# A change to a kernel

A Trainium2 kernel in Tile. Each change is traced through the code before it is run; then its result is given, and at the end why.

## The inputs

From the reference program:

~~~python
D_MODEL = 1024
BATCH = 1
SEQ = 1024
DEPTH = 1
GRID_W = 64
CTX_LEN = 256
EPS = 1e-6
N_MOD = 6
D_RNN = 1024
RG_BLOCKS = 8
RG_BLOCK = D_RNN // RG_BLOCKS
CONV_W = 4
CONV_PAD_L = 2
RG_C = 8.0
MLA_HEADS = 8
QK_NOPE = 64
QK_ROPE = 32
V_HEAD = 64
Q_LORA = 256
KV_LORA = 128
ROPE_BASE = 10000.0
ATTN_SCALE = (QK_NOPE + QK_ROPE) ** -0.5
Q_BLOCK = 128
N_BRANCH = 2
N_EXPERTS = 16
CAPACITY_FACTOR = 2
D_EXPERT = 1024
SPLIT_POINTS = (D_RNN, 2 * D_RNN, 2 * D_RNN + Q_LORA, 2 * D_RNN + Q_LORA + KV_LORA, 2 * D_RNN + Q_LORA + KV_LORA + QK_ROPE)
D_IN = 2 * D_RNN + Q_LORA + KV_LORA + QK_ROPE + N_BRANCH * D_MODEL
kernel_name = "hybrid_rglru_mla_ecmoe_diffusion_layer"
~~~

The reference program's inputs, by name, type and shape:

~~~text
x: float32 [1, 1024, 1024]
c: float32 [1, 1024]
ctx: float32 [1, 256, 1024]
c_ctx: float32 [1024]
w_ada: float32 [1, 1024, 6144]
b_ada: float32 [1, 6144]
g_norm1: float32 [1, 1024]
g_norm2: float32 [1, 1024]
w_in: float32 [1, 1024, 4512]
conv_w: float32 [1, 4, 1024]
conv_b: float32 [1, 1024]
rg_wa: float32 [1, 2, 8, 128, 128]
rg_ba: float32 [1, 2, 1024]
rg_wx: float32 [1, 2, 8, 128, 128]
rg_bx: float32 [1, 2, 1024]
rg_lambda: float32 [1, 2, 1024]
w_rnn_out: float32 [1, 1024, 1024]
g_q_lora: float32 [1, 256]
w_uq: float32 [1, 256, 768]
g_kv_lora: float32 [1, 128]
w_uk: float32 [1, 128, 512]
w_uv: float32 [1, 128, 512]
g_q_nope: float32 [1, 64]
g_q_rope: float32 [1, 32]
g_k_nope: float32 [1, 64]
g_k_rope: float32 [1, 32]
w_mla_out: float32 [1, 512, 1024]
w_o: float32 [1, 1024, 1024]
w_router: float32 [1, 1024, 16]
w_e_gate: float32 [1, 16, 1024, 1024]
w_e_up: float32 [1, 16, 1024, 1024]
w_e_down: float32 [1, 16, 1024, 1024]
~~~

## The kernel

This version passes the check below. Parts that the changes do not touch are left out, as marked.

~~~python
from contextlib import ExitStack
import concourse.bass as bass
import concourse.tile as tile
from concourse import mybir
from concourse._compat import with_exitstack
import concourse._compat as _compat
def _warn_once_fixed(msg, *args, **kwargs):
    kwargs.pop("level", None)
    pass
_compat.warn_once_per_call_stack = _warn_once_fixed
_compat.log.warn_once_per_call_stack = _warn_once_fixed
try:
    import concourse.bass as _b
    _b.log.warn_once_per_call_stack = _warn_once_fixed
except Exception:
    pass
F32 = mybir.dt.float32
F32R = mybir.dt.float32r
I32 = mybir.dt.int32
U32 = mybir.dt.uint32
AF = mybir.ActivationFunctionType
OP = mybir.AluOpType
AX = mybir.AxisListType
P = 128
D = 1024
KD = D // P
SEQ = 1024
NT = SEQ // P
CTX = 256
NCT = CTX // P
TOK = CTX + SEQ
NKT = TOK // P
EPS = 1e-6
HEADS = 8
NOPE = 64
ROPE = 32
HR = ROPE // 2
QD = NOPE + ROPE
KA = QD + 1
VH = 64
QL = 256
KVL = 128
Z2 = QL + KVL + ROPE
SCALE = QD ** -0.5
NE = 16
CAP = 128
C_QKV = 2 * D
C_ZG = 2 * D + Z2
NEG = -3.0e38
PADL = 8
PADR = 120
FIRST = [("w", 0), ("w", 1), ("w", 2), ("w", 3), ("x", 0), ("w", 4), ("x", 1), ("w", 5), ("w", 6), ("w", 7), ("x", 2), ("x", 3)]
@with_exitstack
def layer_kernel(ctx: ExitStack, tc: tile.TileContext, I, rope_tab, out, dbg=None):
    nc = tc.nc
    PSUM = bass.MemoryType.PSUM
    DRAM = bass.MemoryType.DRAM
    def pool(name, **kw):
        return tc.tile_pool(name=name, bufs=1, reuse_waits="tile", **kw)
    x, w_in, w_ada = I["x"][0], I["w_in"][0], I["w_ada"][0]
    consts = ctx.enter_context(tc.tile_pool(name="consts", bufs=1))
    ctx.enter_context(tc.tile_pool(name="padl", bufs=1)).tile([P, PADL], F32, name="padl")
    ctx.enter_context(tc.tile_pool(name="padr", bufs=1, side="right")).tile([P, PADR], F32, name="padr")
    wst = ctx.enter_context(tc.tile_pool(name="wst", bufs=1))
    dram = ctx.enter_context(tc.tile_pool(name="scratch", bufs=1, space=DRAM))
    ps = {}
    def open_psum(name):
        if ps:
            ps["g"].__exit__(None, None, None)
        ps["g"] = pool(name, space=PSUM)
        ps["p"] = ps["g"].__enter__()
    open_psum("ps1")
    def pa(name="pa"):
        return ps["p"].tile([P, 1024], F32, name=name, tag="a", bufs=3)
    def pb(name="pb"):
        return ps["p"].tile([P, 512], F32, name=name, tag="b", bufs=2)
    def split(h, l, src):
        nc.scalar.copy(h, src)
        nc.vector.tensor_tensor(l, src, h.bitcast(F32), OP.subtract)
    def mm3(o, lh, ll, rh, rl, start, stop):
        nc.tensor.matmul(o, lh, rh, start=start, stop=False)
        nc.tensor.matmul(o, lh, rl, start=False, stop=False)
        nc.tensor.matmul(o, ll, rh, start=False, stop=stop)
    def wsplit(src, shape, rt="wr", ht="wh", lt="wl", rb=4, hb=3, lb=3, pl=None, rpl=None):
        pl = pl or wst
        raw = (rpl or pl).tile([P] + shape, F32, name=rt, tag=rt, bufs=rb)
        nc.sync.dma_start(raw, src)
        h = pl.tile([P] + shape, F32R, name=ht, tag=ht, bufs=hb)
        l = pl.tile([P] + shape, F32R, name=lt, tag=lt, bufs=lb)
        split(h, l, raw)
        return h, l
    def krows(w, c0, n):
        return w[:, c0:c0 + n].rearrange("(k p) n -> p k n", p=P)
    def bcast(ap, n):
        return bass.AP(tensor=ap.tensor, offset=ap.offset, ap=[[0, P], [1, n]])
    q_d = dram.tile([HEADS, P, NT, KA], F32, name="q_d")
    k_d = dram.tile([HEADS, P, NKT, KA], F32, name="k_d")
    v_d = dram.tile([HEADS, P, NKT, VH], F32, name="v_d")
    ge_d = dram.tile([KD, P, SEQ], F32, name="ge_d")
    s0_d = dram.tile([KD, P, SEQ], F32, name="s0_d")
    s1_d = dram.tile([KD, P, SEQ], F32, name="s1_d")
    rn_d = dram.tile([KD, P, SEQ], F32, name="rn_d")
    h2_d = dram.tile([SEQ, D], F32, name="h2_d")
    mod_d = dram.tile([4, D], F32, name="mod_d")
    p1c = pool("p1")
    p1 = p1c.__enter__()
    jp = p1.tile([P, P], I32, name="jp")
    nc.gpsimd.iota(jp, pattern=[[1, P]], base=0, channel_multiplier=-1)
    ident = consts.tile([P, P], F32, name="ident")
    nc.vector.tensor_scalar(ident, jp, 0.0, None, op0=OP.is_equal)
    ones = consts.tile([P, 1], F32, name="ones")
    nc.vector.memset(ones, 1.0)
    eps = consts.tile([P, 2], F32, name="eps")
    nc.vector.memset(eps[:, 0:1], EPS)
    nc.vector.memset(eps[:, 1:2], -0.5)
    def rsqrt(ap, shape):
        h = eps[:, 1:2].to_broadcast(shape) if len(shape) == 2 else eps[:, 1:2, None].to_broadcast(shape)
        nc.gpsimd.tensor_tensor(ap, ap, h, OP.pow)
    invn = consts.tile([P, 22], F32, name="invn")
# ... lines 120 to 122 left out
    invq = consts.tile([P, 2, HEADS], F32, name="invq")
    nc.vector.memset(invq[:, 0], 1.0 / (NOPE * SCALE * SCALE))
    nc.vector.memset(invq[:, 1], 1.0 / (ROPE * SCALE * SCALE))
    crow = p1.tile([16, P], F32, name="crow")
    nc.sync.dma_start(crow[0:8, :], I["c"].rearrange("o (k p) -> (o k) p", p=P))
    nc.sync.dma_start(crow[8:16, :], I["c_ctx"].rearrange("(k p) -> k p", p=P))
    warm = pb("warm")
    for _ in range(14):
        nc.tensor.matmul(warm[:, 0:P], ident, ident, start=True, stop=True)
    cp = pb("cp")
    nc.tensor.transpose(cp[:, 0:16], crow, ident[0:16, 0:16])
    sc = consts.tile([P, KD, 2], F32, name="sc")
    nc.scalar.activation(sc.rearrange("p k w -> p w k"), cp[:, 0:16].rearrange("p (w k) -> p w k", w=2), AF.Silu)
    xnp = tc.tile_pool(name="xnp", bufs=1, side="right")
    xn_pool = xnp.__enter__()
    xh = xn_pool.tile([P, KD, TOK], F32R, name="xh")
    xl = xn_pool.tile([P, KD, TOK], F32R, name="xl")
    groups = [(1, [(x, i) for i in range(0, 4)], CTX), (1, [(x, i) for i in range(4, 8)], CTX + 512),
              (0, [(I["ctx"][0], i) for i in range(NCT)], 0)]
    XT, SS = {}, {}
    def load_x(g, js=None):
        if g not in XT:
            SS[g] = p1.tile([P, 8], F32, name="ss", bufs=3)
            XT[g] = []
        for j in js or range(len(groups[g][1])):
            src, i = groups[g][1][j]
            xt = p1.tile([P, D], F32, name="xt", bufs=10)
            nc.sync.dma_start(xt, src[i * P:(i + 1) * P, :])
            XT[g].append(xt)
    def stat_x(g, js=None):
        ss = SS[g]
        js = js or list(range(len(XT[g])))
        for j in js:
            junk = p1.tile([P, D], F32, name="junk", bufs=2)
            if g == 0 or j % 2 == 0:
                nc.scalar.activation(junk, XT[g][j], AF.Square, scale=D ** -0.5, accum_out=ss[:, j:j + 1])
            else:
                nc.vector.scalar_tensor_tensor(junk, XT[g][j], 1.0 / D, XT[g][j], op0=OP.mult, op1=OP.mult,
                                               accum_out=ss[:, j:j + 1])
# ... lines 162 to 164 left out
        for j in js:
            nc.vector.tensor_scalar(XT[g][j], XT[g][j], ss[:, j:j + 1], None, op0=OP.mult)
    modp = [pa("modp") for _ in range(2)]
    macs = p1.tile([P, 2, 512], F32, name="macs")
    def mod_in(k):
        wa = []
        for m in range(2):
            wa.append(p1.tile([P, D], F32, name="wa", tag="wa", bufs=NWA))
# ... lines 173 to 176 left out
        for w in range(2):
            if k == 0:
                nc.vector.tensor_scalar(macs[:, w], wa[1][:, 512:], sc[:, k, w:w + 1], None, op0=OP.mult)
            else:
                nc.vector.scalar_tensor_tensor(macs[:, w], wa[1][:, 512:], sc[:, k, w:w + 1], macs[:, w],
                                               op0=OP.mult, op1=OP.add)
    NWA = 6
    for kind, k in FIRST:
        if kind == "w":
            mod_in(k)
        else:
            load_x(0, [k])
            stat_x(0, [k])
    rows = p1.tile([120, P], F32, name="rows")
    r0 = 0
    RO = {}
    for nm, ap, n in (("g1", I["g_norm1"].rearrange("o (k p) -> (o k) p", p=P), 8),
# ... lines 194 to 202 left out
        r0 += n
    colp = pb("colp")
    nc.tensor.transpose(colp[:, :120], rows, ident[0:120, 0:120])
    colv = consts.tile([P, 120], F32, name="colv")
    nc.vector.tensor_copy(colv, colp[:, :120])
    def col(nm, j, n=1):
        return colv[:, RO[nm] + j:RO[nm] + j + n]
    mo = consts.tile([P, 16, 2], F32, name="mo")
    mrow = [p1.tile([2, D], F32, name="mrow", tag="wa", bufs=NWA) for _ in range(2)]
    for n in range(2):
        nc.scalar.copy(mrow[0][:, n * 512:(n + 1) * 512], modp[0][0:2, n * 512:(n + 1) * 512])
    nc.vector.tensor_copy(mrow[1][:, 0:512], modp[1][0:2, 0:512])
    modc = pb("modc")
    modv = modc[:, 0:32].rearrange("p (d w) -> p d w", w=2)
    for m in range(2):
        for k in range(KD):
            if m == 0 or k < 4:
                nc.tensor.transpose(modv[:, m * KD + k, :], mrow[m][:, k * P:(k + 1) * P], ident[0:2, 0:2])
            else:
                for w in range(2):
                    nc.tensor.matmul(modv[:, m * KD + k, w:w + 1], macs[:, w, (k - 4) * P:(k - 3) * P], ones, start=True, stop=True)
    nc.vector.tensor_tensor(mo, modv, col("bada", 0, 16)[:, :, None].to_broadcast([P, 16, 2]), OP.add)
    A1 = consts.tile([P, KD, 2], F32, name="A1")
# ... lines 226 to 229 left out
    def norm_x(g, ks=range(KD)):
        lat, tiles, off = groups[g]
        w, n = (0 if lat else 1), len(tiles)
        for k in ks:
            pt = pb("pt")
            for j in range(n):
                nc.tensor.transpose(pt[:, j * P:(j + 1) * P], XT[g][j][:, k * P:(k + 1) * P], ident)
            t = p1.tile([P, 512], F32, name="t", bufs=3)
            nc.scalar.activation(t[:, :n * P], pt[:, :n * P], AF.Identity, scale=A1[:, k, w:w + 1], bias=B1[:, k, w:w + 1])
            h = xh[:, k, off:off + n * P]
            nc.vector.tensor_copy(h, t[:, :n * P])
            nc.vector.tensor_tensor(xl[:, k, off:off + n * P], t[:, :n * P], h.bitcast(F32), OP.subtract)
    LT = slice(CTX, TOK)
    items = [(krows(w_in, D + b * P, P), [KD, P]) for b in range(KD)]
    def gate_item(b):
        return ("g", b), [2, 2, P]
    sig_jobs = [(w, b) for b in range(KD) for w in range(2)]
    sig_plan = [1, 1, 1, 2, 1, 1, 2, 3]
    n_early = len(sig_jobs) - sum(sig_plan)
    def sig_item(w, b):
        return krows(w_in, C_ZG + w * D + b * P, P), [KD, P]
    items += [sig_item(*j) for j in sig_jobs[:n_early]]
    items.append((krows(w_in, 0, P), [KD, P]))
# ... lines 253 to 261 left out
    ahead = []
    taken = [0]
    def fetch():
        n = taken[0]
        while len(ahead) < min(n + 1, len(items)):
            src, shape = items[len(ahead)]
            raw = wst.tile([P] + shape, F32, name="wr", tag="wr", bufs=4)
            if isinstance(src, tuple):
                nc.sync.dma_start(raw[:, 0], I["rg_wa"][0, :, src[1]].rearrange("d i j -> i d j"))
                nc.sync.dma_start(raw[:, 1], I["rg_wx"][0, :, src[1]].rearrange("d i j -> i d j"))
            else:
                nc.sync.dma_start(raw, src)
            h = wst.tile([P] + shape, F32R, name="wh", tag="wh", bufs=3)
            l = wst.tile([P] + shape, F32R, name="wl", tag="wl", bufs=3)
            if len(ahead) < NFIRST:
                nc.scalar.copy(h, raw)
                nc.gpsimd.tensor_tensor(l, raw, h.bitcast(F32), OP.subtract)
            else:
                split(h, l, raw)
            ahead.append((h, l))
    def nextw(shape):
        n = taken[0]
        assert items[n][1] == shape, (items[n], shape)
        taken[0] = n + LOOK
        fetch()
        taken[0] = n + 1
        return ahead[n]
    LOOK = 2
    NFIRST = 3
    MP2, N2 = 1, 0
    def zhalf(dst, h, l, n, ks=range(KD)):
        sl = slice(CTX + n * 512, CTX + (n + 1) * 512)
        for k in ks:
            mm3(dst[:, n * 512:(n + 1) * 512], h[:, k, :], l[:, k, :], xh[:, k, sl], xl[:, k, sl], k == 0, k == KD - 1)
    def zblock(dst, ctx_dst=None):
        h, l = nextw([KD, P])
        for n in range(2):
            zhalf(dst, h, l, n)
        if ctx_dst is not None:
            for k in range(KD):
                mm3(ctx_dst, h[:, k, :], l[:, k, :], xh[:, k, 0:CTX], xl[:, k, 0:CTX], k == 0, k == KD - 1)
    taken[0] = NFIRST - 1
    fetch()
    taken[0] = 0
    load_x(1)
    load_x(2)
    first = []
    LOOK = 1
    for j in range(NFIRST):
        h, l = nextw([KD, P])
        first.append((pa("z1"), h, l))
    for k in range(KD):
        norm_x(0, [k])
        for j in range(2):
            zhalf(*first[j], 0, [k])
    stat_x(1)
    zhalf(*first[2], 0)
    norm_x(1)
    stat_x(2)
    norm_x(2)
    LOOK = 2
    p1c.__exit__(None, None, None)
    steps = list(range(4 * KD))
    cur_pool = []
    def mpool():
        return cur_pool[-1]
    macc = {}
    def mod_step(j):
        m, k = divmod(j, KD)
        if k == 0:
            macc[m] = mpool().tile([P, D], F32, name="acc", bufs=1)
            nc.gpsimd.memset(macc[m], 0.0)
            nc.sync.dma_start(macc[m][0:1, :], I["b_ada"][:, (2 + m) * D:(3 + m) * D])
        acc = macc[m]
        raw = wst.tile([P, D], F32, name="wr", tag="wr", bufs=4)
        nc.sync.dma_start(raw, w_ada[k * P:(k + 1) * P, (2 + m) * D:(3 + m) * D])
        nc.vector.scalar_tensor_tensor(acc, raw, sc[:, k, 0:1], acc, op0=OP.mult, op1=OP.add)
        if k == KD - 1:
            row = mpool().tile([1, D], F32, name="g", tag="sg", bufs=1)
            mp = pa("mp")
            for n in range(2):
                sl = slice(n * 512, (n + 1) * 512)
                nc.tensor.matmul(mp[0:1, sl], ones, acc[:, sl], start=True, stop=True)
            nc.scalar.copy(row, mp[0:1, :])
            nc.sync.dma_start(mod_d[m:m + 1, :], row)
    with pool("p2") as p2:
        wqh = p2.tile([P, KD, Z2], F32R, name="wqh")
        wql = p2.tile([P, KD, Z2], F32R, name="wql")
        for j in range(4):
            raw = wst.tile([P, 2, Z2], F32, name="wr", tag="wr", bufs=4)
            nc.sync.dma_start(raw, w_in[2 * j * P:(2 * j + 2) * P, C_QKV:C_QKV + Z2].rearrange("(k p) n -> p k n", p=P))
            split(wqh[:, 2 * j:2 * j + 2], wql[:, 2 * j:2 * j + 2], raw)
        uq = [p2.tile([P, 2, HEADS * QD], F32R, name=f"uq{j}") for j in range(2)]
        for j in range(2):
            raw = wst.tile([P, HEADS * QD], F32, name="wr", tag="wr", bufs=4)
            nc.sync.dma_start(raw, I["w_uq"][0, j * P:(j + 1) * P, :])
            split(uq[0][:, j], uq[1][:, j], raw)
        ukv = [p2.tile([P, 2, 512], F32R, name=f"ukv{j}") for j in range(2)]
        raw = wst.tile([P, 2, 512], F32, name="wr", tag="wr", bufs=4)
# ... lines 361 to 363 left out
        gl = p2.tile([P, Z2], F32, name="gl")
# ... lines 365 to 367 left out
        p2.tile([P, 136], F32, name="pad2")
        gq = p2.tile([P, QD], F32, name="gq")
        nc.sync.dma_start(gq[:, 0:NOPE], bcast(I["g_q_nope"], NOPE))
        nc.sync.dma_start(gq[:, NOPE:QD], bcast(I["g_q_rope"], ROPE))
        gk = p2.tile([P, NOPE], F32, name="gk")
        nc.sync.dma_start(gk, bcast(I["g_k_nope"], NOPE))
        rt = p2.tile([P, NT, 2, HR], F32, name="rt")
        nc.sync.dma_start(rt, rope_tab.rearrange("(t p) w r -> p t w r", p=P))
        def rope(dst1, dst2, x1, x2, cs, sn, shape):
            tmp = p2.tile([P, 2, HEADS, HR], F32, name="rtmp", bufs=1)
            a, b = (tmp[:, j] if len(shape) == 3 else tmp[:, j, 0] for j in range(2))
            nc.vector.tensor_tensor(a, x1, sn, OP.mult)
            nc.vector.tensor_tensor(b, x2, sn, OP.mult)
            nc.vector.tensor_tensor(dst1, x1, cs, OP.mult)
            nc.vector.tensor_tensor(dst1, dst1, b, OP.subtract)
            nc.vector.tensor_tensor(dst2, x2, cs, OP.mult)
            nc.vector.tensor_tensor(dst2, dst2, a, OP.add)
        def zq(i):
            lat = i >= NCT
            c0 = 0 if lat else QL
            zp = pb("zq")
            for k in range(KD):
                mm3(zp[:, c0:Z2], xh[:, k, i * P:(i + 1) * P], xl[:, k, i * P:(i + 1) * P],
                    wqh[:, k, c0:], wql[:, k, c0:], k == 0, k == KD - 1)
            st = p2.tile([P, 40], F32, name="st", bufs=3)
            sq = p2.tile([P, HEADS * QD], F32, name="sq", bufs=1)
            segs = [(0, 0, QL), (1, QL, KVL), (2, QL + KVL, ROPE)][0 if lat else 1:]
            for j, o, n in segs:
                nc.scalar.activation(sq[:, 0:n], zp[:, o:o + n], AF.Square, accum_out=st[:, j:j + 1])
# ... lines 397 to 400 left out
            zn = p2.tile([P, Z2], F32, name="zn", bufs=2)
            for j, o, n in segs:
                nc.vector.scalar_tensor_tensor(zn[:, o:o + n], zp[:, o:o + n], st[:, j:j + 1], gl[:, o:o + n],
                                               op0=OP.mult, op1=OP.mult)
            return zn, st
        def qkv(i, zn, st, then):
            lat = i >= NCT
            t = i - NCT
            tp = pb("tp")
            m0 = 0 if lat else 2
            for m in range(m0, 3):
                nc.tensor.transpose(tp[:, m * P:(m + 1) * P], zn[:, m * P:(m + 1) * P], ident)
            zh = p2.tile([P, 3, P], F32R, name="zh", bufs=1)
            zl = p2.tile([P, 3, P], F32R, name="zl", bufs=1)
            split(zh[:, m0:3], zl[:, m0:3], tp[:, m0 * P:3 * P].rearrange("p (m t) -> p m t", t=P))
            nzp = then()
            sq = p2.tile([P, HEADS * QD], F32, name="sq", bufs=1)
            kv = pa("kv")
            for j in range(2):
                mm3(kv[:, j * 512:(j + 1) * 512], zh[:, 2], zl[:, 2], ukv[0][:, j], ukv[1][:, j], True, True)
# ... lines 421 to 425 left out
            kf = p2.tile([P, HEADS, KA], F32, name="kf", bufs=2)
# ... lines 427 to 431 left out
            if lat:
                kr = p2.tile([P, ROPE], F32, name="kr", bufs=2)
# ... lines 434 to 437 left out
            vf = p2.tile([P, 512], F32, name="vf", bufs=1)
            nc.scalar.copy(vf, kv[:, 512:1024])
            nc.sync.dma_start(v_d[:, :, i, :].rearrange("h p d -> p h d"), vf.rearrange("p (h d) -> p h d", d=VH))
            if not lat:
                return nzp
            qp = pa("qp")
            for n in range(2):
                for k in range(2):
# ... lines 446 to 448 left out
            sq2 = p2.tile([P, HEADS * QD], F32, name="sq", bufs=1)
# ... lines 450 to 456 left out
            qf = p2.tile([P, HEADS, KA], F32, name="qf", bufs=2)
# ... lines 458 to 466 left out
            qr = p2.tile([P, HEADS, ROPE], F32, name="qr", bufs=1)
# ... lines 468 to 472 left out
            nc.sync.dma_start(q_d[:, :, t, :].rearrange("h p d -> p h d"), qf)
            return nzp
        def fill_block(dst, fn, zz=None):
            if zz is None:
                zz = pa("z1")
                zblock(zz)
            g = p2.tile([P, SEQ], F32, name="g", tag="sg", bufs=1)
            nc.scalar.activation(g, zz, fn)
            nc.sync.dma_start(dst, g)
        cur_pool.append(p2)
        order = list(range(NCT, NKT)) + list(range(NCT))
        fill = [(ge_d[b], AF.Gelu_apprx_tanh) for b in range(KD)]
        fill += [((s0_d, s1_d)[w][b], AF.Sigmoid) for w, b in sig_jobs[:n_early]]
        zhalf(*first[0], 1)
        zp = zq(order[0])
        for f in first[1:]:
            zhalf(*f, 1)
        for zz, _, _ in first:
            fill_block(*fill.pop(0), zz)
        for j, i in enumerate(order):
            zp = qkv(i, *zp, lambda: zq(order[j + 1]) if j + 1 < len(order) else None)
            if fill:
                fill_block(*fill.pop(0))
            for _ in range(MP2):
                if steps and steps[0] < N2:
                    mod_step(steps.pop(0))
    p3c = pool("p3")
    p3 = p3c.__enter__()
    if True:
        p4c = None
        def sig_block(dst, mid=None):
            zz = pa("zg")
            zblock(zz)
            if mid:
                mid()
            if p4c:
                sg = wst.tile([P, SEQ], F32, name="wr", tag="wr", bufs=4)
            else:
                sg = p3.tile([P, SEQ], F32, name="sg", tag="sg", bufs=1)
            nc.scalar.activation(sg, zz, AF.Sigmoid)
            nc.sync.dma_start(dst, sg)
        def conv_part(b):
            zc, zz = pb("z0c"), pa("z0")
            zblock(zz, zc[:, 0:CTX])
            xr = p3.tile([P, TOK], F32, name="xr", bufs=2)
            for o, src, n in ((0, zc, CTX), (CTX, zz, SEQ)):
                nc.scalar.activation(xr[:, o:o + n], src[:, 0:n], AF.Identity, scale=col("cw", 16 + b), bias=col("cb", b))
                for k in (0, 1, 3):
                    lo, hi = max(0, 2 - k), min(n, n + 2 - k)
                    nc.vector.scalar_tensor_tensor(xr[:, o + lo:o + hi], src[:, lo + k - 2:hi + k - 2], col("cw", 8 * k + b),
                                                   xr[:, o + lo:o + hi], op0=OP.mult, op1=OP.add)
            xrh = p3.tile([P, TOK], F32R, name="xrh", bufs=2)
            xrl = p3.tile([P, TOK], F32R, name="xrl", bufs=2)
            return xr, xrh, xrl
        def lru_part(b, xr, xrh, xrl):
            gh, gl_ = nextw([2, 2, P])
            gates = []
            for d in range(2):
                for g, bn in ((0, "ba"), (1, "bx")):
                    gc, gz = pb("gc"), pa("gz")
                    for n in range(2):
                        sl = slice(CTX + n * 512, CTX + (n + 1) * 512)
                        mm3(gz[:, n * 512:(n + 1) * 512], gh[:, g, d], gl_[:, g, d], xrh[:, sl], xrl[:, sl], True, True)
                    mm3(gc[:, 0:CTX], gh[:, g, d], gl_[:, g, d], xrh[:, 0:CTX], xrl[:, 0:CTX], True, True)
                    r = p3.tile([P, TOK], F32, name=("r", "i")[g], bufs=2)
                    bias = col(bn, d * 8 + b)
                    nc.scalar.activation(r[:, CTX:], gz, AF.Sigmoid, bias=bias)
                    nc.scalar.activation(r[:, 0:CTX], gc[:, 0:CTX], AF.Sigmoid, bias=bias)
                    gates.append(r)
            av, vv = [], []
            for d in range(2):
                v = p3.tile([P, TOK], F32, name="vv", bufs=2)
                nc.scalar.activation(v, gates[2 * d], AF.Tanh, scale=p8[:, d * 8 + b:d * 8 + b + 1])
                vv.append(v)
            for d in range(2):
                r, gi = gates[2 * d:2 * d + 2]
                a = p3.tile([P, TOK], F32, name="av", bufs=2)
                nc.scalar.activation(a, r, AF.Exp, scale=m8[:, d * 8 + b:d * 8 + b + 1])
                nc.vector.tensor_tensor(r, a, a, OP.mult)
                nc.vector.scalar_tensor_tensor(vv[d], r, 1.0, vv[d], op0=OP.add, op1=OP.mult)
                nc.gpsimd.tensor_tensor(gi, gi, xr, OP.mult)
                av.append(a)
            def rest():
                for d in range(2):
                    r, gi = gates[2 * d:2 * d + 2]
                    a, v = av[d], vv[d]
                    nc.scalar.activation(v, v, AF.Sqrt)
                    nc.vector.tensor_tensor(gi, gi, v, OP.mult)
                    if d == 0:
                        nc.vector.tensor_tensor_scan(r, a, gi, 0.0, OP.mult, OP.add)
                    else:
                        nc.vector.tensor_tensor_scan(r[:, 0:CTX][:, ::-1], a[:, 0:CTX][:, ::-1], gi[:, 0:CTX][:, ::-1],
                                                     0.0, OP.mult, OP.add)
                        nc.vector.tensor_tensor_scan(r[:, LT][:, ::-1], a[:, LT][:, ::-1], gi[:, LT][:, ::-1],
                                                     r[:, 0:1], OP.mult, OP.add)
                hf, hb = gates[0], gates[2]
                ge = p3.tile([P, SEQ], F32, name="ge", bufs=1)
                nc.sync.dma_start(ge, ge_d[b])
                nc.vector.tensor_tensor(hf[:, LT], hf[:, LT], hb[:, LT], OP.add)
                nc.vector.tensor_tensor(ge, ge, hf[:, LT], OP.mult)
                nc.sync.dma_start(rn_d[b], ge)
            return rest
        rh, rl = [], []
        def load_rn(n=None):
            for k in range(len(rh), n or min(len(rh) + 2, KD - 1)):
                t = wst.tile([P, SEQ], F32, name="wr", tag="wr", bufs=4)
                nc.sync.dma_start(t, rn_d[k])
                rh.append(p4.tile([P, SEQ], F32R, name=f"rh{k}"))
                rl.append(p4.tile([P, SEQ], F32R, name=f"rl{k}"))
                split(rh[k], rl[k], t)
        jobs = sig_jobs[n_early:]
        cur_pool.append(p3)
        with tc.manual_schedule(engines={mybir.EngineType.Activation}):
            nxt = conv_part(0)
            sp = consts.tile([P, 8, 16], F32, name="sp")
            lam = col("lam", 0, 16)
            nlam, mag, z, s, s2, p_, p8, m8 = (sp[:, j] for j in range(8))
            nc.vector.tensor_scalar(nlam, lam, -1.0, None, op0=OP.mult)
            nc.vector.tensor_tensor(mag, lam, nlam, OP.max)
# ... lines 592 to 603 left out
            nc.vector.tensor_scalar(m8, p_, -8.0, None, op0=OP.mult)
            split(nxt[1], nxt[2], nxt[0])
            for b in range(KD):
                cur = nxt
                if b + 1 < KD:
                    nxt = conv_part(b + 1)
                rest = lru_part(b, *cur)
                if b + 1 < KD:
                    split(nxt[1], nxt[2], nxt[0])
                for n in range(sig_plan[b]):
                    w, bb = jobs.pop(0)
                    if b == KD - 1 and n == 1:
                        assert not steps
                        p3c.__exit__(None, None, None)
                        p4c = pool("p4")
                        p4 = p4c.__enter__()
                    sig_block((s0_d, s1_d)[w][bb], rest if n == 0 else load_rn if b == KD - 1 else None)
                    for _ in range(4):
                        if steps:
                            mod_step(steps.pop(0))
            load_rn(KD)
    xnp.__exit__(None, None, None)
    wr = consts.tile([P, KD, NE], F32, name="wrt")
    nc.sync.dma_start(wr, krows(I["w_router"][0], 0, NE))
    mrow = p4.tile([16, P], F32, name="mrow2")
    nc.sync.dma_start(mrow, mod_d[1:3, :].rearrange("m (k p) -> (m k) p", p=P))
    mc_p = pb("mc")
    nc.tensor.transpose(mc_p[:, 0:16], mrow, ident[0:16, 0:16])
    mc = p4.tile([P, 2, KD], F32, name="mc")
    nc.vector.tensor_copy(mc, mc_p[:, 0:16].rearrange("p (m k) -> p m k", m=2))
    nc.vector.scalar_tensor_tensor(mc[:, 1], mc[:, 1], 1.0, col("g2", 0, 8), op0=OP.add, op1=OP.mult)
    lb_p = pb("lb")
    for k in range(KD):
        nc.tensor.matmul(lb_p[:, 0:NE], mc[:, 0, k:k + 1].to_broadcast([P, P]), wr[:, k, :], start=(k == 0), stop=(k == KD - 1))
    lb = consts.tile([P, NE], F32, name="lb")
# ... lines 639 to 643 left out
    for e in range(2):
        for nm, val in (("h", 1.0), ("l", 0.0)):
            v = p5.tile([P, NKT, P], F32R, name=f"v{nm}{e}")
            vt[nm, e] = v
            o = slice(VH, P) if e == 0 else slice(0, VH)
            nc.vector.tensor_scalar(v[:, :, o], ident[:, None, 0:VH].to_broadcast([P, NKT, VH]), 0.0, val,
                                    op0=OP.mult, op1=OP.add)
    QT, dn, PR = {}, {}, {}
    FULL = (0, 5)
    vf = []
    for e in range(2):
        v = p5.tile([P, len(FULL), P], F32, name=f"vf{e}")
        nc.gpsimd.memset(v[:, :, slice(VH, P) if e == 0 else slice(0, VH)], 1.0)
        vf.append(v)
    pmt = ["b"]
    def pm1(name):
        return ps["p"].tile([P, 512], F32, name=name, tag=pmt[0], bufs=2 if pmt[0] == "b" else 3)
    def load_head(h):
        kraw = p5.tile([P, 1024], F32, name="kraw", bufs=2)[:, 0:NKT * KA].rearrange("p (t d) -> p t d", d=KA)
        nc.sync.dma_start(kraw, k_d[h])
        qraw = p5.tile([P, 896], F32, name="qraw", bufs=2)[:, 0:NT * KA].rearrange("p (t d) -> p t d", d=KA)
        nc.sync.dma_start(qraw, q_d[h])
        vraw = p5.tile([P, NKT, VH], F32, name="vraw", bufs=2)
        nc.sync.dma_start(vraw, v_d[h])
        PR[h] = (qraw, kraw, vraw)
    def head_ops(h):
        e = h % 2
        qraw, kraw, vraw = PR.pop(h)
        qh = p5.tile([KA, SEQ], F32R, name="qh", bufs=2)
        ql = p5.tile([KA, SEQ], F32R, name="ql", bufs=2)
        kh = p5.tile([KA, TOK], F32R, name="kh", bufs=2)
        kl = p5.tile([KA, TOK], F32R, name="kl", bufs=2)
        mx = p5.tile([P, 64], F32, name="mx", bufs=2)[:, 0:4 * NT].rearrange("p (g t) -> p g t", t=NT)
        QT[h] = (qh, ql, kh, kl, mx)
        o = slice(0, VH) if e == 0 else slice(VH, P)
        def tr(src, n0, n1, dh, dl):
            def f():
                tp = pm1("qkt")
                for t in range(n0, n1):
                    nc.tensor.transpose(tp[0:KA, (t - n0) * P:(t - n0 + 1) * P], src[:, t, :], ident)
                split(dh[:, n0 * P:n1 * P], dl[:, n0 * P:n1 * P], tp[0:KA, 0:(n1 - n0) * P])
            return f
        def tv():
            nc.scalar.copy(vt["h", e][:, :, o], vraw)
            nc.gpsimd.tensor_tensor(vt["l", e][:, :, o], vraw, vt["h", e][:, :, o].bitcast(F32), OP.subtract)
            for n, kt in enumerate(FULL):
                nc.gpsimd.tensor_copy(vf[e][:, n, o], vraw[:, kt, :])
        def pmx(t, g):
            def f():
                pm = pm1("pm")
                nc.tensor.matmul(pm[:, 0:320], qh[:, t * P:(t + 1) * P], kh[:, g * 320:(g + 1) * 320],
                                 start=True, stop=True)
                nc.vector.tensor_reduce(mx[:, g, t:t + 1], pm[:, 0:320], axis=AX.X, op=OP.max)
            return f
        def fin(n):
            def f():
                tt = slice(4 * n, 4 * n + 4)
                nc.vector.tensor_tensor(mx[:, 0:2, tt], mx[:, 0:2, tt], mx[:, 2:4, tt], OP.max)
                nc.vector.tensor_tensor(mx[:, 0, tt], mx[:, 0, tt], mx[:, 1, tt], OP.max)
                mr = pm1("mr")
                for t in range(4):
                    nc.tensor.transpose(mr[0:1, t * P:(t + 1) * P], mx[:, 0, 4 * n + t:4 * n + t + 1], ident)
                nc.scalar.activation(qh[0:1, n * 512:(n + 1) * 512], mr[0:1, :], AF.Copy, scale=-1.0)
            return f
        slots = [[] for _ in range(4 * NKT)]
        k03, q03, k47, k89, q47 = (tr(*a) for a in ((kraw, 0, 4, kh, kl), (qraw, 0, 4, qh, ql), (kraw, 4, 8, kh, kl),
# ... lines 710 to 715 left out
        slots[36].append(fin(1))
        return slots
    load_head(0)
    load_head(1)
    pre = [f for fs in head_ops(0) for f in fs]
    for b in range(KD):
        h, l = nextw([KD, P])
        po = pa("ro")
        for k in range(KD):
            for n in range(2):
                sl = slice(n * 512, (n + 1) * 512)
                mm3(po[:, sl], h[:, k], l[:, k], rh[k][:, sl], rl[k][:, sl], k == 0, k == KD - 1)
        sg = p4.tile([P, SEQ], F32, name="s0", bufs=1)
        nc.sync.dma_start(sg, s0_d[b])
        nc.vector.tensor_tensor(sg, po, sg, OP.mult)
        nc.sync.dma_start(s0_d[b], sg)
        for _ in range(len(pre) if b == KD - 1 else max(0, 7 * (b - 1))):
            if pre:
                pre.pop(0)()
    p4c.__exit__(None, None, None)
    atp = pool("atp")
    at_pool = atp.__enter__()
    ath = at_pool.tile([P, 4, SEQ], F32R, name="ath")
    atl = at_pool.tile([P, 4, SEQ], F32R, name="atl")
    p6ac = pool("p6a")
    p6a = p6ac.__enter__()
    with pool("p5a") as p5a:
        def scores(h, kt, side=None):
            qh, ql, kh, kl, _ = QT[h]
            ks = slice(kt * P, (kt + 1) * P)
            pr = p5a.tile([P, SEQ], F32, name="pr", bufs=3)
            for n in range(2):
                if side:
                    side(n)
                sp_ = ps["p"].tile([P, 512], F32, name="s", bufs=3)
# ... lines 751 to 753 left out
            if kt in FULL:
                return pr, None
            ph = p5a.tile([P, SEQ], F32R, name="ph", bufs=2)
            pl = p5a.tile([P, SEQ], F32R, name="pl", bufs=2)
            split(ph, pl, pr)
            return ph, pl
        def finish(h, po):
            e, j = h % 2, h // 2
            if e == 0:
                dn["n"] = p5a.tile([P, SEQ], F32, name="num", bufs=1)
                dn["d"] = p5a.tile([P, SEQ], F32, name="den", bufs=1)
            num, den = dn["n"], dn["d"]
            no, do = (slice(0, VH), slice(VH, P)) if e == 0 else (slice(VH, P), slice(0, VH))
            for n in range(2):
                sl = slice(n * 512, (n + 1) * 512)
# ... lines 769 to 774 left out
        def norm_step():
            j, num, den, sl = norm.pop(0)
            nc.vector.reciprocal(den[:, sl], den[:, sl])
            nc.gpsimd.tensor_tensor(num[:, sl], num[:, sl], den[:, sl], OP.mult)
            split(ath[:, j, sl], atl[:, j, sl], num[:, sl])
        open_psum("ps5")
        pmt[0] = "pm"
        steps = [(h, kt) for h in range(HEADS) for kt in range(NKT)]
        with tc.manual_schedule(engines={mybir.EngineType.PE}):
            nxt = scores(0, 0)
            for i, (h, kt) in enumerate(steps):
                ph, pl = nxt
                if kt == 0:
                    po = [ps["p"].tile([P, 512], F32, name="po", bufs=2) for _ in range(2)]
                    ops = head_ops(h + 1) if h + 1 < HEADS else [[]] * (4 * NKT)
                    if h + 2 < HEADS:
                        load_head(h + 2)
                def side(n):
                    for f in ops[4 * kt + n]:
                        f()
                if i + 1 < len(steps):
                    nxt = scores(*steps[i + 1], side)
                else:
                    side(0)
                    side(1)
                for n in range(2):
                    side(2 + n)
                    sl = slice(n * 512, (n + 1) * 512)
                    if pl is None:
                        nc.tensor.matmul(po[n], vf[h % 2][:, FULL.index(kt)], ph[:, sl], start=kt == 0, stop=kt == NKT - 1)
                    else:
                        mm3(po[n], vt["h", h % 2][:, kt], vt["l", h % 2][:, kt], ph[:, sl], pl[:, sl], kt == 0, kt == NKT - 1)
                if norm and kt > 1:
# ... lines 808 to 818 left out
    NME, NMA, NWR = 12, 18, 4
    xring, raws, used = [], [], [0]
    def load_raw():
# ... lines 822 to 824 left out
        if m < NME:
            pl, tg, nb = xring[0]
        elif m < NME + 2 or m >= NME + NMA + 2:
            pl, tg, nb = wst, "wr", 4
        else:
            pl, tg, nb = xring[1]
        raw = pl.tile([P, D], F32, name=tg, tag=tg, bufs=nb)
# ... lines 832 to 834 left out
    def split_raw():
        n = len(pairs)
        while len(raws) <= n:
            load_raw()
        h = wst.tile([P, D], F32R, name="wh", tag="wh", bufs=3)
        l = wst.tile([P, D], F32R, name="wl", tag="wl", bufs=3)
        split(h, l, raws[n])
        pairs.append((h, l))
    open_psum("ps6")
    aff = consts.tile([P, 4, 2, NE], F32, name="aff")
    with pool("p6b", side="right") as p6b, pool("p6", side="right") as p6:
        def merged():
            return [p6.tile([P, KD, 512], F32R, name=nm, tag=nm, bufs=1) for nm in ("mh", "ml")]
        mh, ml = merged()
        bc = {}
        for m in range(3):
            bc[m] = p6.tile([P, D], F32, name=f"bc{m}")
            nc.sync.dma_start(bc[m], bcast(mod_d[m], D))
        g2b = p6.tile([P, D], F32, name="h2", bufs=2)
        nc.sync.dma_start(g2b, bcast(I["g_norm2"], D))
        nc.vector.scalar_tensor_tensor(bc[2], bc[2], 1.0, g2b, op0=OP.add, op1=OP.mult)
        for hf in range(2):
# ... lines 857 to 859 left out
            for bb in range(KD // 2):
                h, l = nextw([4, 2 * P])
                po = pa("mo")
                for u in range(2):
                    ws = slice(u * P, (u + 1) * P)
                    for k in range(4):
                        mm3(po[:, u * 512:(u + 1) * 512], h[:, k, ws], l[:, k, ws], ath[:, k, ts], atl[:, k, ts], k == 0, k == 3)
                for u in range(2):
                    b = 2 * bb + u
                    a0 = p6a.tile([P, 512], F32, name="a0", bufs=4)
                    nc.sync.dma_start(a0, s0_d[b][:, ts])
                    s1 = p6a.tile([P, 512], F32, name="s1", bufs=4)
                    nc.sync.dma_start(s1, s1_d[b][:, ts])
                    nc.vector.tensor_tensor(s1, po[:, u * 512:(u + 1) * 512], s1, OP.mult)
                    nc.vector.tensor_tensor(s1, s1, a0, OP.add)
                    split(mh[:, b], ml[:, b], s1)
            if hf == 1:
                p6ac.__exit__(None, None, None)
                atp.__exit__(None, None, None)
                p7e = tc.tile_pool(name="p7e", bufs=1, reuse_waits="tile")
# ... lines 880 to 883 left out
            for n in range(2):
# ... lines 885 to 891 left out
                if n == 0:
                    lg = pa("lg")
                for t in range(4):
                    tt = hf * 4 + t
                    po = pb("xo")
                    for k in range(KD):
                        h, l = wo[k // 2]
                        mm3(po, mh[:, k, t * P:(t + 1) * P], ml[:, k, t * P:(t + 1) * P], h[:, k % 2], l[:, k % 2],
                            k == 0, k == KD - 1)
                    if n == 0:
                        xx = p6.tile([P, D], F32, name="xx", bufs=4)
                        nc.sync.dma_start(xx, x[tt * P:(tt + 1) * P, :])
                        xt.append(xx)
                        stt.append(consts.tile([P, 8], F32, name="st6", bufs=5))
                    xx, st = xt[t], stt[t]
                    tmp = p6.tile([P, 512], F32, name="xtmp", bufs=2)
                    nc.vector.tensor_tensor(tmp, po, bc[0][:, ns], OP.mult)
                    nc.vector.tensor_tensor(xx[:, ns], xx[:, ns], tmp, OP.add)
                    tp = pa("xnt")
                    for k in range(4):
                        nc.tensor.transpose(tp[:, k * P:(k + 1) * P], xx[:, n * 512 + k * P:n * 512 + (k + 1) * P], ident)
                    xnt = p6.tile([P, 512], F32, name="xnt", bufs=2)
# ... lines 914 to 932 left out
                    h2 = p6.tile([P, D], F32, name="h2", bufs=2)
# ... lines 934 to 937 left out
    gcol = consts.tile([P, NE], F32, name="gcol")
    icol = consts.tile([P, NE], I32, name="icol")
    with pool("p7a", side="right") as p7a, pool("p7", side="right") as p7:
        xring.append((p7a, "ma", NMA))
        bc5 = p7.tile([P, D], F32, name="bc5")
        nc.sync.dma_start(bc5, bcast(mod_d[3], D))
        VT = ("hdh", "hdl", "y", "silu")
        ap_ = pb("affT")
        for c in range(4):
            nc.tensor.transpose(ap_[0:32, c * P:(c + 1) * P], aff[:, c].rearrange("p h e -> p (h e)"), ident)
        Vs = [p7.tile([32, 512], F32, name=f"V{j}", tag=VT[j], bufs=1) for j in range(3)]
        vals = p7.tile([32, CAP], F32, name="vals")
        idx = p7.tile([32, CAP], U32, name="idx")
        pk = p7.tile([32, 4, CAP], F32, name="pk", tag=VT[3], bufs=1)
        sl4 = p7.tile([P, 4, 32], F32, name="sl4")
        V = Vs[0]
        nc.vector.tensor_copy(V, ap_[0:32, :])
        for r in range(CAP // 8):
            v8 = vals[:, 8 * r:8 * r + 8]
            nc.vector.max(v8, V)
            W = V
            if r + 1 < CAP // 8:
                V2 = Vs[(r + 1) % 3]
                nc.vector.match_replace(V2, v8, V, NEG)
                V = V2
# ... lines 963 to 967 left out
        nc.vector.tensor_copy(pk[:, 3], idx[:, ::-1])
        sp4 = pb("sel")
        for j in range(4):
            nc.tensor.transpose(sp4[:, j * 32:(j + 1) * 32], pk[:, j], ident[0:32, 0:32])
# ... lines 972 to 974 left out
        msk = consts.tile([P, NE], F32, name="msk")
# ... lines 976 to 980 left out
        XR, XG, G, H, HT = {}, {}, {}, {}, {}
        out_rows = out[0]
        def wk(nm, e, k):
            assert worder[used[0]] == (nm, e, k)
            used[0] += 1
            while len(pairs) < used[0]:
                split_raw()
            return pairs[used[0] - 1]
        def tsplit(src, nm):
            nb = 2 if nm == "xg" else 1
            hh = p7.tile([P, KD, P], F32R, name=nm + "h", tag=nm + "h", bufs=nb)
            ll = p7.tile([P, KD, P], F32R, name=nm + "l", tag=nm + "l", bufs=nb)
            for n in range(2):
                tp = pb(nm + "t")
                for k in range(4):
                    kk = 4 * n + k
                    nc.tensor.transpose(tp[:, k * P:(k + 1) * P], src[:, kk * P:(kk + 1) * P], ident)
                split(hh[:, 4 * n:4 * n + 4], ll[:, 4 * n:4 * n + 4], tp.rearrange("p (k t) -> p k t", t=P))
            return hh, ll
        def gather(e):
            XR[e] = xg = p7.tile([P, D], F32, name="xg", tag="xg", bufs=1)
            nc.gpsimd.indirect_dma_start(out=xg, out_offset=None, in_=h2_d,
                                         in_offset=bass.IndirectOffsetOnAxis(ap=icol[:, e:e + 1], axis=0))
        def proj(nm, e, op_, mid=None, km=KD - 2):
            po = pa(nm)
            for k in range(KD):
                if k == km and mid:
                    mid()
                h, l = wk(nm, e, k)
                for n in range(2):
                    sl = slice(n * 512, (n + 1) * 512)
                    mm3(po[:, sl], op_[0][:, k], op_[1][:, k], h[:, sl], l[:, sl], k == 0, k == KD - 1)
            return po
        def split_xg(e):
            XG[e] = tsplit(XR.pop(e), "xg")
        def split_hid(e):
            HT[e] = tsplit(H.pop(e), "hd")
        def gate(e):
            po = proj("w_e_gate", e, XG[e], (lambda: split_hid(e - 1)) if e else None)
            s = p7.tile([P, D], F32, name="silu", tag="silu", bufs=1)
            nc.scalar.activation(s, po, AF.Silu)
            G[e] = s
        def up(e):
            po = proj("w_e_up", e, XG[e], (lambda: split_xg(e + 1)) if e + 1 < NE else None)
            hid = G.pop(e)
            nc.vector.tensor_tensor(hid, po, hid, OP.mult)
            H[e] = hid
        def down(e):
            if e + 1 == NE:
                split_hid(e)
            po = proj("w_e_down", e, HT.pop(e))
            y = p7.tile([P, D], F32, name="y", tag="y", bufs=1)
            nc.vector.scalar_tensor_tensor(y, po, gcol[:, e:e + 1], bc5, op0=OP.mult, op1=OP.mult)
            nc.gpsimd.indirect_dma_start(out=out_rows, out_offset=bass.IndirectOffsetOnAxis(ap=icol[:, e:e + 1], axis=0),
                                         in_=y, in_offset=None, compute_op=OP.add)
# ... lines 1036 to 1047 left out
_INS = ["x", "c", "ctx", "c_ctx", "w_ada", "b_ada", "g_norm1", "g_norm2", "w_in", "conv_w", "conv_b", "rg_wa", "rg_ba",
        "rg_wx", "rg_bx", "rg_lambda", "w_rnn_out", "g_q_lora", "w_uq", "g_kv_lora", "w_uk", "w_uv", "g_q_nope",
        "g_q_rope", "g_k_nope", "g_k_rope", "w_mla_out", "w_o", "w_router", "w_e_gate", "w_e_up", "w_e_down"]
def _rope_table():
    import numpy as _np
    rows = _np.repeat(_np.arange(SEQ // 64, dtype=_np.float32), 64)
    cols = _np.tile(_np.arange(64, dtype=_np.float32), SEQ // 64)
    n = ROPE // 4
    inv = (_np.float32(10000.0) ** (-_np.arange(n, dtype=_np.float32) / _np.float32(n))).astype(_np.float32)
    ang = _np.concatenate([rows[:, None] * inv, cols[:, None] * inv], axis=-1).astype(_np.float32)
    return _np.ascontiguousarray(_np.stack([_np.cos(ang), _np.sin(ang)], axis=1).astype(_np.float32))
def kernel(**inputs):
# ... lines 1060 to 1066 left out
    for name in _INS:
        a = _np.ascontiguousarray(inputs[name])
        arrays[f"in_{name}_dram"] = a
        args[name] = nc.dram_tensor(f"in_{name}_dram", a.shape, _mybir.dt.from_np(a.dtype), kind="ExternalInput").ap()
    tab = _rope_table()
    arrays["rope_dram"] = tab
    rope = nc.dram_tensor("rope_dram", tab.shape, _mybir.dt.float32, kind="ExternalInput").ap()
    out = nc.dram_tensor("out_0_dram", (1, SEQ, D), _mybir.dt.float32, kind="ExternalOutput").ap()
# ... lines 1075 to 1079 left out
~~~

## The check

Each version is built for the chip and then run in the instruction-level simulator with its race detector on. The run must end, and the outputs must be finite and agree with the reference within bounds. A version can fail by a data race, a semaphore race, a deadlock, NaN or inf, wrong values, a read of memory that it has not written, or a refusal by the build. The simulator fills memory that was never written with NaN and refuses most reads of bytes that still belong to an earlier tile. Tile gives a tile its slot at its first write; tiles of one tag take their slots in the order in which the code first writes them, while other ready work may be reordered; a deadlock over slots is found when the kernel is built. The race detector takes semaphore waits and drains, with what follows from them, as order. Queue order serves between TensorE's matmuls and transposes, except in the row-tile case below; on another engine it does not order a compute instruction's write after an earlier compute instruction's read, whatever the distance. It also counts as data races, when nothing orders them, two engines on one PSUM bank and 32-partition quadrant, reads included; two matmuls from different row tiles of one tiling mode into one bank and quadrant; and two Pool instructions in which different Q7 cores both read or both write the same 16 partitions, the cores being counted from each operand's start partition. A wait on an engine's compute instruction covers its earlier compute instructions. Most reads of SBUF or PSUM bytes last written under another tensor's name are refused, padding included.

## Change 1, to the kernel above

~~~diff
--- before.py
+++ after.py
@@ -288,7 +288,7 @@
         return ahead[n]
     LOOK = 2
     NFIRST = 3
-    MP2, N2 = 1, 0
+    MP2, N2 = 4, 4 * KD
     def zhalf(dst, h, l, n, ks=range(KD)):
         sl = slice(CTX + n * 512, CTX + (n + 1) * 512)
         for k in ks:
@@ -337,7 +337,7 @@
         nc.sync.dma_start(raw, w_ada[k * P:(k + 1) * P, (2 + m) * D:(3 + m) * D])
         nc.vector.scalar_tensor_tensor(acc, raw, sc[:, k, 0:1], acc, op0=OP.mult, op1=OP.add)
         if k == KD - 1:
-            row = mpool().tile([1, D], F32, name="g", tag="sg", bufs=1)
+            row = acc[0:1, :]
             mp = pa("mp")
             for n in range(2):
                 sl = slice(n * 512, (n + 1) * 512)
@@ -496,13 +496,24 @@
             for _ in range(MP2):
                 if steps and steps[0] < N2:
                     mod_step(steps.pop(0))
+    assert not steps
+    open_psum("ps3")
+    def pz(name):
+        return ps["p"].tile([P, 1024], F32, name=name, tag="z", bufs=2)
     p3c = pool("p3")
     p3 = p3c.__enter__()
     if True:
         p4c = None
-        def sig_block(dst, mid=None):
-            zz = pa("zg")
-            zblock(zz)
+        def sig_mm():
+            zz = pz("zg")
+            h, l = nextw([KD, P])
+            for n in range(2):
+                for k in range(0, KD, 2):
+                    zhalf(zz, h, l, n, (k, k + 1))
+                    yield zz
+        def sig_block(dst, mid=None, mm=None):
+            for zz in mm or sig_mm():
+                pass
             if mid:
                 mid()
             if p4c:
@@ -512,7 +523,7 @@
             nc.scalar.activation(sg, zz, AF.Sigmoid)
             nc.sync.dma_start(dst, sg)
         def conv_part(b):
-            zc, zz = pb("z0c"), pa("z0")
+            zc, zz = ps["p"].tile([P, 512], F32, name="z0c", bufs=1), pz("z0")
             zblock(zz, zc[:, 0:CTX])
             xr = p3.tile([P, TOK], F32, name="xr", bufs=2)
             for o, src, n in ((0, zc, CTX), (CTX, zz, SEQ)):
@@ -526,24 +537,26 @@
             return xr, xrh, xrl
         def lru_part(b, xr, xrh, xrl):
             gh, gl_ = nextw([2, 2, P])
-            gates = []
+            gates, vv = [], []
+            zg = sig_mm()
             for d in range(2):
                 for g, bn in ((0, "ba"), (1, "bx")):
-                    gc, gz = pb("gc"), pa("gz")
+                    gc = ps["p"].tile([P, 512], F32, name="gc", bufs=1)
+                    gz = ps["p"].tile([P, 1024], F32, name="gz", bufs=1)
                     for n in range(2):
                         sl = slice(CTX + n * 512, CTX + (n + 1) * 512)
                         mm3(gz[:, n * 512:(n + 1) * 512], gh[:, g, d], gl_[:, g, d], xrh[:, sl], xrl[:, sl], True, True)
                     mm3(gc[:, 0:CTX], gh[:, g, d], gl_[:, g, d], xrh[:, 0:CTX], xrl[:, 0:CTX], True, True)
-                    r = p3.tile([P, TOK], F32, name=("r", "i")[g], bufs=2)
+                    next(zg)
+                    r = p3.tile([P, TOK], F32, name=("r", "i")[g], bufs=3 - g)
                     bias = col(bn, d * 8 + b)
                     nc.scalar.activation(r[:, CTX:], gz, AF.Sigmoid, bias=bias)
                     nc.scalar.activation(r[:, 0:CTX], gc[:, 0:CTX], AF.Sigmoid, bias=bias)
                     gates.append(r)
-            av, vv = [], []
-            for d in range(2):
                 v = p3.tile([P, TOK], F32, name="vv", bufs=2)
                 nc.scalar.activation(v, gates[2 * d], AF.Tanh, scale=p8[:, d * 8 + b:d * 8 + b + 1])
                 vv.append(v)
+            av = []
             for d in range(2):
                 r, gi = gates[2 * d:2 * d + 2]
                 a = p3.tile([P, TOK], F32, name="av", bufs=2)
@@ -571,7 +584,7 @@
                 nc.vector.tensor_tensor(hf[:, LT], hf[:, LT], hb[:, LT], OP.add)
                 nc.vector.tensor_tensor(ge, ge, hf[:, LT], OP.mult)
                 nc.sync.dma_start(rn_d[b], ge)
-            return rest
+            return rest, zg
         rh, rl = [], []
         def load_rn(n=None):
             for k in range(len(rh), n or min(len(rh) + 2, KD - 1)):
@@ -582,7 +595,7 @@
                 split(rh[k], rl[k], t)
         jobs = sig_jobs[n_early:]
         cur_pool.append(p3)
-        with tc.manual_schedule(engines={mybir.EngineType.Activation}):
+        with tc.manual_schedule(engines={mybir.EngineType.Activation, mybir.EngineType.PE}):
             nxt = conv_part(0)
             sp = consts.tile([P, 8, 16], F32, name="sp")
             lam = col("lam", 0, 16)
@@ -607,21 +620,19 @@
                 cur = nxt
                 if b + 1 < KD:
                     nxt = conv_part(b + 1)
-                rest = lru_part(b, *cur)
+                rest, zg = lru_part(b, *cur)
                 if b + 1 < KD:
                     split(nxt[1], nxt[2], nxt[0])
                 for n in range(sig_plan[b]):
                     w, bb = jobs.pop(0)
                     if b == KD - 1 and n == 1:
-                        assert not steps
                         p3c.__exit__(None, None, None)
                         p4c = pool("p4")
                         p4 = p4c.__enter__()
-                    sig_block((s0_d, s1_d)[w][bb], rest if n == 0 else load_rn if b == KD - 1 else None)
-                    for _ in range(4):
-                        if steps:
-                            mod_step(steps.pop(0))
+                    sig_block((s0_d, s1_d)[w][bb], rest if n == 0 else load_rn if b == KD - 1 else None,
+                              zg if n == 0 else None)
             load_rn(KD)
+    open_psum("ps4")
     xnp.__exit__(None, None, None)
     wr = consts.tile([P, KD, NE], F32, name="wrt")
     nc.sync.dma_start(wr, krows(I["w_router"][0], 0, NE))
~~~

### Trace

1. Hunks in order.
 - `MP2, N2 = 4, 4 * KD`: mod steps run in p2, four per trip.
 - `row = acc[0:1, :]`: drops the "sg" row tile; row 0 of "acc" is overwritten.
 - `assert not steps`, `open_psum("ps3")`, `pz`: ps1 closes; tag "z" has 2 bufs of two banks.
 - `sig_mm` is a generator of eight pieces; `sig_block` takes `mm`.
 - `conv_part`: z0c has 1 buf and z0 moves to tag "z".
 - `lru_part`: gc 1 buf, gz 1 buf, `next(zg)` between gate groups, "r" 3 bufs, Tanh moved into the `d` loop, `rest, zg` returned.
 - `manual_schedule` now covers PE as well as Activation.
 - Main loop: mod steps removed, `zg` handed to the first `sig_block`; `open_psum("ps4")` at the end.

2. Mod steps. `order` has NKT = 10 entries, so up to 40 pops serve 32 steps. `steps[0] < N2` means 0..31 < 32, always true. Trips 0..7 pop 4 each, the last being step 31 in trip 7. `assert not steps` holds.

3. `row = acc[0:1, :]`. The two ones-matmuls read `acc`, then `nc.scalar.copy(row, mp[0:1, :])` writes row 0, then a DMA reads it. Both accesses are on one tile, so the write-after-read and read-after-write are tracked. The operands are ScalarE from PSUM to SBUF in F32, on one partition, which is legal. The next `macc[m]` is a new "acc" tile in a single slot and waits for the DMA. Closed by the tile dependencies.

4. Space in p2, because "acc" (4096 bytes) is new there.
 - p2: wqh and wql 26624, uq 12288, ukv 8192, gl 1664, pad2 544, gq 384, gk 256, rt 1024, rtmp 1024, st 480, sq 3072, zn 3328, zh and zl 3072, kf 6208, kr 256, vf 2048, qf 6208, qr 1024, sg 4096, acc 4096. Sum 85888.
 - Others: wst 40960, xh and xl 81920, pads 512, printed consts with 32-byte rounding about 3.5 KB.
 - The total is about 212.8 KB against about 208 KiB. It just fits on the printed tiles, but parts of `qkv` and some consts lines are left out, so the last few hundred bytes are not certain.
 - p1 on the same sum is 512 + 512 + 96 + 40960 + 8192 + 4096 + 24576 + 512 + 6144 = 85600. The passing version therefore already comes within 288 bytes of the new p2.
 - p3 loses acc (4096) and gains one "r" buffer (5120): 84992, below p2.
 No refusal follows from the printed lines.

5. PSUM banks. ps3 holds z 2×2 = 4, z0c 1, gc 1, gz 2: total 8. Does any `pa` or `pb` run inside ps3 and add a tag? `sig_block`, `conv_part` and `lru_part` use `pz` or their own names, and `mod_step` is no longer called. `load_rn` takes no PSUM. ps4 opens before `pb("mc")` and holds tags a and b, 8 banks. Closed.

6. Generator counts. `sig_mm` yields 2 × 4 = 8 times. Four `next(zg)` run n = 0 with k pairs (0,1)..(6,7); `sig_block` resumes with n = 1 for four more and leaves `zz` set. A generator object is truthy, so `mm or sig_mm()` picks `zg`. All 1024 columns are written before the Sigmoid. Closed.

7. Weight item order. Per b the old order was conv(b+1), gates(b), sig. The first `next(zg)` calls `nextw([KD, P])` after `nextw([2, 2, P])` and before any other item, so the order is the same and the shape assertion is unaffected. The order is right, but the moment of the call has moved, and that needs its own step.

8. Does the earlier `nextw` hold a slot problem? "wh" and "wl" have bufs=3, and LOOK is 2 at this point.
 - Let the gate item be n. `nextw` sets `taken[0] = n + LOOK`, and `while len(ahead) < min(n + 1, len(items))` in `fetch` fills to length n+3: items n, n+1, n+2 exist. Their three "wh" tiles fill the three slots, item n+2 taking the slot of conv item n-1, whose matmuls are already issued.
 - The first gate group (d=0, g=0) issues its matmuls on `gh`, then `next(zg)` runs `nextw` for item n+1. It sets taken to n+3 and fills to length n+4, so item n+3 is fetched now.
 - Item n+3 is past NFIRST, so `split(h, l, raw)` issues `nc.scalar.copy(h, src)` on ScalarE. That first write needs a "wh" slot, and all three belong to n, n+1 and n+2.
 - n+1 is the weight `zg` goes on reading until `sig_block`. n+2 has not been used yet. n, the gate weight, is read by the three remaining gate groups. The soonest release is therefore after the fourth gate group (d=1, g=1) on TensorE.

9. Can ScalarE run its later work before that copy? The block is `tc.manual_schedule(engines={mybir.EngineType.Activation, mybir.EngineType.PE})`, so both engines keep code order. On ScalarE the copy for n+3 comes directly before `nc.scalar.activation(r[:, CTX:], gz, AF.Sigmoid, bias=bias)` of the first gate, since `next(zg)` stands above it. The PSUM page of the Trainium skill says the ScalarE queue is strict FIFO, so nothing overtakes at run time either.

10. Does TensorE reach the fourth gate group without that Sigmoid? The second group needs a new `gz` tile, and now `gz` has bufs=1 (gc too). Its slot is released only when the first group's `gz` has been read by the two Sigmoid activations. So:
 - the ScalarE copy of n+3 waits for the "wh" slot of n, hence for gate group 4 on TensorE;
 - gate group 4 follows group 2 on TensorE, which waits for `gz`;
 - `gz` waits for the first Sigmoid on ScalarE;
 - that Sigmoid stands behind the copy.
 This is a closed cycle, already at b = 0, where item n+3 certainly exists. Before the change the sig `nextw` came after all four gates' activations, so the same copy waited only on work already ahead of it.

11. Could the cycle be broken by another path? A free "wh" slot would need bufs=4 or LOOK=1, and the printed lines end with `LOOK = 2` and `bufs=3`. The DMA into raw "wr" (4 bufs) can run ahead and changes nothing, since the copy is the blocked write. VectorE's subtract into "wl" reads the tile that the copy writes, so it waits for the copy, and is not needed for the cycle.

12. Remaining places. "r" at 3 bufs and "i" at 2: gates take two r's per block, released by `rest`. Tanh of d=0 after its two gates reads `gates[0]`, already written, and its scale `p8` is set before the loop. The z ring holds conv z0 and zg in two slots; z0 is released by `conv_part`'s ScalarE and VectorE reads. No second fault appears here.

13. Weighing. The slot cycle between ScalarE and TensorE holds on every schedule, because both engines are pinned to code order and it occurs in the first block. The tight p2 sum is only a possibility. The forecast is that the build finds a deadlock over the "wh" and `gz` slots.

Verdict before the run: it deadlocks (chance of passing: 4 in 100).

### Result

The version deadlocked.

~~~text
DeadlockException: Deadlock detected!
Tile ge_3009 (needed by I-3010, InstDMACopy from kernel.py::583) is waiting for a slot of tag 'ge' (without tag= or offset=, a tile's tag is its name) of pool 'p3' (bufs=1); all of that tag's slots are held by ge_2769.
Tile wh_2649 (needed by I-2651, InstTensorCopy from kernel.py::78) is waiting for a slot of tag 'wh' (without tag= or offset=, a tile's tag is its name) of pool 'wst' (bufs=3); all of that tag's slots are held by wh_2426, wh_2541, wh_2630.
Tile gz_2663 (needed by I-2664, InstMatmult from kernel.py::81) is waiting for a slot of tag 'gz' (without tag= or offset=, a tile's tag is its name) of pool 'ps3' (bufs=1); all of that tag's slots are held by gz_2635.
Tile wr_3019 (needed by I-3020, InstDMACopy from kernel.py::273) is waiting for a slot of tag 'wr' (without tag= or offset=, a tile's tag is its name) of pool 'wst' (bufs=4); all of that tag's slots are held by wr_2646, wr_2779, wr_2868, wr_2886.
If the tiles on a line above must be live at the same time, raise bufs= for their tag or give some of them another tag.
  line 1086, in kernel: with _tile.TileContext(nc) as tc:
~~~

## Trying a fix

Steps 8 to 10 found this cycle. On the message's lines, `wh_2649` is item n+3's copy, shut out by `wh_2426`, `wh_2541` and `wh_2630`; `gz_2663` is the second gate group, held up by `gz_2635`. Only the prefetch must wait until the gate matmuls are issued.

~~~diff
--- before.py
+++ after.py
@@ -507,6 +507,8 @@
         def sig_mm():
             zz = pz("zg")
-            h, l = nextw([KD, P])
+            h, l = ahead[taken[0]]
             for n in range(2):
+                if n == 1:
+                    nextw([KD, P])
                 for k in range(0, KD, 2):
                     zhalf(zz, h, l, n, (k, k + 1))
~~~

The weight at `ahead[taken[0]]` is already fetched because LOOK is 2. `nextw` now runs when `sig_block` resumes the generator, after all four gate groups, so item n+3's copy waits only on earlier TensorE work. No other `nextw` falls between, so item order and shape assertion hold. No tile is added. A later slot cycle, or the tight p2 and p3 space, could still appear, but the printed rings release in code order. Chance of passing: 83 in 100.

The patched version passed the check.

The run confirms, in simulation only and not on a chip, that moving the `nextw` call removes the cycle and that no later slot cycle or space refusal follows. The patch cures the fault. The interleaved `next(zg)` pieces, the pinned engines and the buffer counts stay. It gives up the earlier place of item n+3's fetch, in the first gate group, where no "wh" slot was free for its copy.

## Why change 1 failed

The deciding rule comes from the message and the code: a first write waits for a slot, and later work on an engine under `manual_schedule` cannot pass it. Before the change the sigmoid block's `nextw` ran only after `lru_part`, so the prefetch copy followed every gate Sigmoid in code order and waited only on gate matmuls that nothing behind the copy could hold up.

On a chip. The build stops while the instructions are being ordered, so no program exists and nothing reaches a chip.

The trace in hindsight. The forecast was right, and steps 8 to 10 decided it. One detail of step 10 is false: only one Sigmoid, the one that writes `r[:, CTX:]`, reads `gz`, while the other reads `gc`; the cycle stands with that one. Step 4's p2 sum, 85888 bytes, recounts correctly over the printed tiles; the patched version keeps the p2 change and passes, so the doubt about the last few hundred bytes is settled. The passes given in steps 3, 5 and 6 to `row = acc[0:1, :]`, the eight banks and the generator's eight pieces are also borne out by the patched version. No second fault was named, and none showed.

To carry over. When a call that prefetches into a full ring is moved between the producers and consumers of another ring, find which engine does the prefetch's first write, what must finish to free its slot, and whether that work waits on an instruction standing later in the same engine's fixed order.
